# A change to a kernel

A Trainium2 kernel in raw Bass. Each change is traced through the code before it is run; then its result is given, and at the end why.

## The inputs

From the reference program:

~~~python
D_MODEL = 1024
BATCH = 1
SEQ = 256
DEPTH = 2
HEAD_DIM = 64
N_HEAD_SLOTS = D_MODEL // HEAD_DIM
MIX_WIDTH = N_HEAD_SLOTS * HEAD_DIM
HEADS_PER_MIXER = N_HEAD_SLOTS // 2
KV_HEADS = 2
GROUP = HEADS_PER_MIXER // KV_HEADS
HQ = HEADS_PER_MIXER * HEAD_DIM
KVW = KV_HEADS * HEAD_DIM
Q_BLOCK = 128
NSA_CMP_LEN = 32
NSA_CMP_STRIDE = 16
NSA_SEL_LEN = 64
NSA_SEL_TOP = 8
NSA_WINDOW = 512
NSA_FORCE = 1e4
SWA_WINDOW = 128
MOBA_BLOCK = 256
MOBA_TOP = 3
MOBA_Q_CHUNK = 32
REL_BUCKETS = 32
REL_MAX_DIST = 128
D_FF = ((8 * D_MODEL // 3 + 255) // 256) * 256
RMS_EPS = 1e-6
NEG = -1e30
AB_WIDTH = HQ + 6 * KVW + 3 * HEADS_PER_MIXER + HQ + 2 * KVW
CD_WIDTH = HQ + 2 * KVW + 3 * HQ
N_EVEN = (DEPTH + 1) // 2
N_ODD = DEPTH // 2
DEPTH_2 = 1
MIX_WIDTH_2 = D_MODEL
D_CONV = MIX_WIDTH_2 // 2
D_SSM = MIX_WIDTH_2 - D_CONV
CONV_HEAD_DIM = 64
CONV_HEADS = D_CONV // CONV_HEAD_DIM
CONV_WIDTH = 3
SSM_GROUP_CH = 16
SSM_GROUPS = D_SSM // SSM_GROUP_CH
SSM_STATE = 64
N_MOD = 9
def setup_inputs(seed=0):
    out = dict(first_inputs(seed))
    for name, value in second_inputs(seed + 1).items():
        if name != "x":
            out[name + "_2"] = value
    return out
def setup_inputs(seed=0):
    import zlib
    import numpy as np
    out = dict(_drawn_inputs(seed))
    spreads = {}
    factors = {'swa_sinks': 8.0,
     'b_mod_2': 3.171,
     'ffn1_norm_2': 8.0,
     'mix_norm_2': 3.829,
     'lambda_re_2': 64.0,
     'lambda_im_2': 29.6,
     'log_dt_2': 40.12,
     'ssm_b_re_2': 42.832,
     'ssm_b_im_2': 39.384,
     'ssm_c_re_2': 44.232,
     'ssm_c_im_2': 34.904,
     'glu_b_2': 56.613,
     'out_norm_conv_2': 35.513,
     'out_norm_ssm_2': 32.341,
     'ffn2_norm_2': 8.0}
    for name, (base, spread) in spreads.items():
        noise = np.random.default_rng([zlib.crc32(name.encode()), seed]).standard_normal(out[name].shape)
        drawn = base * np.exp(spread * noise) if base else spread * noise
        out[name] = __import__('jax').numpy.asarray(drawn.astype(out[name].dtype))
    for name, factor in factors.items():
        out[name] = (out[name] * factor).astype(out[name].dtype)
    return out
~~~

## The kernel

This version passes the check below. Parts that the changes do not touch are left out, as marked.

~~~python
import math
from contextlib import ExitStack
import numpy as np
import concourse.bass as bass
from concourse import mybir
NEG = -1e30
RAW, HL, AHEAD = 5, 6, 4
COLS, HALF = 2048, 1024
WORK0, NWORK = 4, 4
WIDE = ("f3",)
LNEXP = "natural_log_exp_and_others"
def small_items():
# ... lines 13 to 25 left out
def stream_plan():
    def mods(first, n):
        return [("mod", 2 * first + i) for i in range(2 * n)]
    def ws(name, n):
        return [("w", (name, i)) for i in range(n)]
# ... lines 31 to 37 left out
    def weave(main, extra, tail=5, head=0):
        out, e = [], list(extra)
        for i, x in enumerate(main):
            out.append(x)
            want = min(len(extra), max(0, i + 1 - head) * len(extra) // (len(main) - tail - head))
# ... lines 43 to 53 stand in the diff
    plan += weave(ffn("f2"), mods(32, 8), 5, 4)
    plan += ws("in2", 8) + ws("glu", 1) + ws("o2", 4)
    plan += weave(ffn("f3"), mods(40, 2), 16, 4)
    return plan
# ... lines 58 to 62 left out
    def up(self, *events, by=1):
        self.n += by
        for ev in events:
            self.value[ev] = self.n
        return self.sem, by
    def at(self, event):
        return self.sem, self.value.get(event, 1) if Tally.counting else self.value[event]
    def now(self):
        return self.sem, self.n
# ... lines 72 to 77 left out
    def wait_ge(self, sem, v):
        if v > self.met.get(id(sem), 0):
            self.met[id(sem)] = v
            self.e.wait_ge(sem, v)
class Banks:
# ... lines 83 to 86 left out
        self.idle, self.bank, self.before, self.holder = list(range(self.n)), {}, {}, {}
    def take(self, key):
        i = self.idle.pop(0)
        self.bank[key], self.before[key], self.holder[i] = i, self.holder.get(i), key
        return i
    def give(self, key):
        self.idle.append(self.bank[key])
class Walk:
    def __init__(self, plan, units, where, order):
        self.plan, self.units, self.where, self.order = plan, units, where, order
        self.at_unit = {u: n for n, u in enumerate(units)}
        self.place = sorted(self.at_unit[u] for u in order)
        self.load, self.unit, self.freed, self.hl = 0, 0, set(), set()
# ... lines 100 to 103 left out
    def catch_up(self, n, ahead=0):
        a = self.unit
        while self.unit < min(n + 1 + ahead, len(self.units)):
            j, h = self.units[self.unit]
            s = self.order.get((j, h))
            if j >= self.load or (s is not None and s >= HL and s - HL not in self.hl):
                assert self.unit > n
                break
            if h == 1:
                self.freed.add(j)
                self.more()
            self.unit += 1
        return self.units[a:self.unit]
    def weight(self, key, half, ahead=AHEAD):
        j = self.where[key]
        n = self.at_unit[j, half]
        if self.plan[j][0] == "raw":
            return self.catch_up(n)
        return self.catch_up(n, self.place[min(self.order[j, half] + ahead, len(self.place) - 1)] - n)
# ... lines 123 to 129 left out
    def spare(self, n):
        a = self.unit
        for _ in range(n):
            if self.unit < len(self.units) and self.plan[self.units[self.unit][0]][0] == "mod":
                self.catch_up(self.unit - 1, 1)
        return self.units[a:self.unit]
    def mods(self, col, ahead=2):
        last = max(i for i, p in enumerate(self.plan) if p[0] == "mod" and 2 * p[1] < col)
        return self.catch_up(self.at_unit[last, 1], ahead)
def build(nc, xT, small, vecs, ssm, consts, firsts, WS, scratch, gates_out, out):
# ... lines 140 to 142 left out
    O = mybir.AluOpType
    F = mybir.ActivationFunctionType
    X_AX = mybir.AxisListType.X
    so, sw = offsets(small_items())
    co, cw = offsets(const_items())
    fo, fw = offsets(first_items())
    plan = stream_plan()
# ... lines 150 to 155 stand in the diff
            return ctx.enter_context(nc.sbuf_tensor(name, shape, dt))
        def tally(name):
            return Tally(nc, ctx, name)
        PS = ctx.enter_context(nc.psum_tensor("PS", [128, 8, 512], fp32))
        SM = sb("SM", [128, sw])
        CN = sb("CN", [128, cw])
        rawt = sb("raw", [128, RAW, COLS])
# ... lines 163 to 165 left out
        TMP = sb("TMP", [128, 8, 256])
        SQ = sb("SQ", [128, 8, 256])
        HB = sb("HB", [128, 2, 8, 256], f32r)
        HH, HLo = HB[:, 0], HB[:, 1]
# ... lines 170 to 173 left out
        MV = sb("MV", [128, 168])
        AV = sb("AV", [128, 8])
# ... lines 176 to 178 left out
        RS = sb("RS", [128, 4, 256])
# ... lines 180 to 182 left out
        SC = sb("SC", [128, 13312])
# ... lines 184 to 186 left out
        P, A, D, G = tally("pe_done"), tally("act_done"), tally("dve_done"), tally("pool_done")
        IN = [tally(f"chunk{i}") for i in range(RAW)]
        SMALL, XIN, FIRST, CONST = tally("small_in"), tally("x_in"), tally("first_in"), tally("const_in")
# ... lines 190 to 194 left out
        banks = Banks(NWORK)
        HF, SIL = [FB[:, o:o + 512].rearrange("p (a n) -> p a n", a=2) for o in (0, 512)]
        def S(n):
            o, w = so[n]
            return SM[:, o:o + w]
# ... lines 200 to 204 left out
        def bank(key):
            return PS[:, WORK0 + banks.bank[key], :]
# ... lines 207 to 210 left out
        def turned(k):
            return PS[:, k % 4, k // 4 * 256:k // 4 * 256 + 256]
# ... lines 213 to 224 left out
        def flat(a):
            return a.rearrange("p a b -> p (a b)")
# ... lines 227 to 237 left out
        FMT = SC[:, 0:3328].rearrange("p (t n) -> p t n", t=13)
        VT = SC[:, 3328:4608].rearrange("p (q n) -> p q n", q=2)
# ... lines 240 to 261 left out
        H2 = [(HH[:, k, :], HLo[:, k, :]) for k in range(8)]
# ... lines 263 to 278 left out
        def dense(q0, ktile, vcol, bh, b, gate=None, sink=False, last=True):
# ... lines 280 to 288 left out
        dt_, th, n_, r_, s1, c1, cs, sn = Wv[0:8]
# ... lines 290 to 317 left out
        def pe(e):
# ... lines 319 to 326 left out
            def take(key):
                i = banks.take(key)
                last = banks.before[key]
                if last is not None and last[0] != "idle":
                    w.wait_ge(*freed(last))
                return PS[:, WORK0 + i, :]
# ... lines 333 to 347 left out
            def mods(col):
                walk.mods(col)
            def weight(key, half):
                walk.weight(key, half)
                w.wait_ge(*D.at(("lo", order[where[key], half])))
                return split(key, half)
            def used(key, half):
                walk.done(key, half)
                return "unit", order[where[key], half]
            def mm3(o, wt, src, k, start, stop, tag):
                w.wait_ge(*A.at(("hh", tag, k)))
                mm(o, wt[0], src[0], start, False)
                mm(o, wt[1], src[0], False, False)
                w.wait_ge(*D.at(("hlo", tag, k)))
                return mm(o, wt[0], src[1], False, stop)
            def linear_fm(key, src, tag, kt, nt, prs=None):
                for pr in prs or range(nt // 2):
                    ps = take((key, pr))
                    for h in range(2):
                        half, t = (2 * pr + h) * 2 // nt, (2 * pr + h) % (nt // 2)
                        wt = [x.rearrange("p (t k n) -> p t k n", t=nt // 2, k=kt) for x in weight(key, half)]
                        for k in range(kt):
                            i = mm3(ps[:, h * 256:(h + 1) * 256], [x[:, t, k, :] for x in wt], src[k], k,
                                    h == 0 and k == 0, k == kt - 1, tag)
                        evs = [used(key, half)] if nt == 2 or h == 1 else []
                        i.then_inc(*P.up(("lin", key, pr), *evs))
                    banks.give((key, pr))
            def linear_tm(o, key, half, ks, wt, start, stop):
                for qt in range(2):
                    for k in ks:
                        l = [x[:, qt * 128:qt * 128 + 128] for x in H2[k]]
                        x = [y[:, k - ks[0], :] for y in wt]
                        mm(o(qt), l[0], x[0], start and qt == 0 and k == ks[0], False)
                        mm(o(qt), l[1], x[0], False, False)
                        i = mm(o(qt), l[0], x[1], False, stop and k == ks[-1])
                i.then_inc(*P.up(("lin", key, half), used(key, half)))
            def keys_values(key, between=()):
                ps = take((key, 0))
                wt = [x.rearrange("p (k n) -> p k n", k=8) for x in weight(key, 0)]
                for k in range(8):
                    i = mm3(ps[:, 0:256], [x[:, k, :] for x in wt], H2[k], k, k == 0, k == 7, key[0])
                i.then_inc(*P.up(used(key, 0)))
                for f, g in between:
                    f(g)
                wt = [x.rearrange("p (k n) -> p k n", k=8) for x in weight(key, 1)]
                linear_tm(lambda qt: ps[:, 256 + qt * 128:384 + qt * 128], key, 1, range(8), wt, False, True)
                banks.give((key, 0))
            def values_only(key, between=()):
                ps = take((key, 0))
                for half in range(2):
                    for f, g in between if half else ():
                        f(g)
                    wt = [x.rearrange("p (k n) -> p k n", k=4) for x in weight(key, half)]
                    linear_tm(lambda qt: ps[:, qt * 256:qt * 256 + 256], key, half, range(4 * half, 4 * half + 4), wt,
                              half == 0, half == 1)
                banks.give((key, 0))
# ... lines 404 to 415 left out
            def linear_out(name, ks):
                for k in ks:
                    key = (name, k // 2)
                    wt = weight(key, k % 2)
                    w.wait_ge(*A.at(("hh", name, k)))
                    w.wait_ge(*D.at(("hlo", name, k)))
                    rows(name, (HH, HLo), k, wt, k == 0, k == 7, [used(key, k % 2)])
            def total(ps, k, tag, first, last):
                w.wait_ge(*D.at(("total", tag, k)))
                x = mm(ps[:, 0:256], means2[:, :], SQ[:, k, :], first, last)
# ... lines 426 to 433 stand in the diff
                    if tag == "ab":
                        w.wait_ge(*XIN.at("in"))
                        w.wait_ge(*CONST.at("in"))
                    elif qt:
                        busy_wide(fill[1])
                    for k in range(8):
                        if tag != "ab" and k % 4 == 0:
                            w.wait_ge(*D.at(("x", tag, qt, k // 4)))
                        e.transpose(turned(k)[:, qt * 128:qt * 128 + 128], X[:, qt, k * 128:k * 128 + 128], C("ident"))
                for qt in range(2):
                    if qt and tag != "ab":
                        busy_wide(fill[2])
                    ps = take(("rb", tag, qt))
                    w.wait_ge(*D.at(("dg", tag, qt)))
                    mm(ps[:, 0:128], nones[:, :], dg[:, qt, :], True, True).then_inc(*P.up(("rb", tag, qt)))
# ... lines 449 to 451 left out
            def ffn(tag, slow, gcol):
                def down(j):
                    key = (tag, "dn", j // 2)
                    wt = weight(key, j % 2)
                    w.wait_ge(*D.at(("hdl", tag, j)))
                    rows(tag, (HDH, HDL), j % 3, wt, j == 0, j == 21, [("down", tag, j), used(key, j % 2)])
                for j in range(22):
# ... lines 459 to 461 left out
                    wt = [[x.rearrange("p (k n) -> p k n", k=8) for x in weight(key, 0)]]
# ... lines 463 to 467 left out
                    for g, k in turns:
# ... lines 469 to 477 left out
                        if k == 7:
                            i.then_inc(*P.up(("in", tag, j, g), used(key, g)))
# ... lines 480 to 499 left out
            def scores(tag, U_, p):
                pair = (2 * p, 2 * p + 1)
                ps = [take(("s", tag, i)) for i in pair]
                w.wait_ge(*A.at(("fm", tag) if tag == "cd" or p < 6 else "third"))
# ... lines 504 to 523 left out
            def pv(b, pr, g, o, l, r, stop):
                first = (b + pr // 2, g) not in opened
                opened.add((b + pr // 2, g))
                return mm(o, l, r, first, stop)
            def values(tag, U_, p):
                pair = (2 * p, 2 * p + 1)
                for i in pair:
                    w.wait_ge(*A.at(("free", ("t", tag, i))))
                nh, nk = U_[2 * p][9], U_[2 * p][8] + 1
                steps = [(n, kt) for n in range(0, nh, 2) for kt in range(nk)]
                for n, kt in steps:
                    for i in pair:
                        vcol, b, last, qt, h0 = [U_[i][x] for x in (2, 4, 7, 8, 10)]
                        g, pr = h0 // 4, (h0 + n) % 4
                        p4 = p_slot(tag, i).rearrange("p (h k n) -> p k h n", h=nh, k=nk)
                        x = pv(b, pr, g, o_ap(b, pr, g, qt), VT[:, kt, vcol + g * 64:vcol + g * 64 + 64],
                               p4[:, kt, n:n + 2, :], last and kt == nk - 1)
                        if (n, kt) == steps[-1]:
                            x.then_inc(*P.up(("v", tag, i)))
            def out_half(name, ks, qt, gives=1, begins=0):
                def half_ready(k):
                    wt = weight((name, k // 2), k % 2)
                    w.wait_ge(*A.at(("hh", name, k)))
                    w.wait_ge(*D.at(("hlo", name, 7 if qt or begins else max(k, 3))))
                    if begins and not qt:
                        w.wait_ge(*D.at(("hlo", name, 3)))
                    return wt
                ends = ks[-1] == 7 and qt == gives
                for k in ks[:-2] if ends else ks:
                    wt = half_ready(k)
                    rows(name, (HH, HLo), k, wt, k == begins, k == 7, [used((name, k // 2), k % 2)] if qt == gives else [],
                         (qt,))
                if ends:
                    wts = [half_ready(k) for k in ks[-2:]]
                    for h in range(2):
# ... lines 559 to 565 stand in the diff
                ps = take(("tab", q))
# ... lines 567 to 578 stand in the diff
                wt = [x.rearrange("p (k n) -> p k n", k=8) for x in weight(key, h)]
                if p == 4:
                    w.wait_ge(*A.at(("proj", "ab", 4)))
                if p == 5:
                    linear_tm(lambda qt: ps[:, 256 + qt * 128:384 + qt * 128], key, 1, range(8), wt, False, True)
                else:
                    for k in range(8):
                        i = mm3(ps[:, h * 256:(h + 1) * 256], [x[:, k, :] for x in wt], H2[k], k, h == 0 and k == 0,
                                k == 7, "ab")
                    i.then_inc(*P.up(used(key, h), *([("lin", key, 0)] if h else [])))
            ps = take("gates")
            w.wait_ge(*D.at("gatew"))
            for k in range(8):
                mm(ps[0:24, 0:256], wgh[:, k, :], HH[:, k, :], k == 0, False)
# ... lines 593 to 597 left out
            w.wait_ge(*A.at(("free", "gates")))
# ... lines 599 to 626 left out
            def cmp_scores(qt):
# ... lines 628 to 630 left out
                for h in range(4):
                    for g in range(2):
                        i = mm(ps[g][:, h * nk:(h + 1) * nk], FMT[g * 64:g * 64 + 64, h, qt * 128:qt * 128 + 128],
                               KC[g * 64:g * 64 + 64, 0:nk], h == 0, True)
                        if h == 3:
                            i.then_inc(*P.up(("cs", qt, g)))
                for g in range(2):
                    banks.give(("cs", qt, g))
            def cmp_turn(qt, hh):
# ... lines 640 to 645 left out
                x.then_inc(*P.up(("ct", qt, hh)))
# ... lines 647 to 841 left out
        def act(e):
            w = Waits(e)
            walk = Walk(plan, units, where, order)
            def fn(o, a, f, **k):
                return e.activation(o, a, f, **k)
            def high(us):
                for j, h in us:
                    if plan[j][0] == "w":
                        s = order[j, h]
                        w.wait_ge(*loaded(j))
                        if s >= HL:
                            w.wait_ge(*P.at(("unit", s - HL)))
                        fn(HI[:, s % HL, :], raw_half(j, h), F.Copy).then_inc(*A.up(("hi", s)))
            def use(key, half, ahead=AHEAD):
                high(walk.weight(key, half, ahead))
                walk.done(key, half)
# ... lines 858 to 876 left out
            def spread(tag):
                for qt in range(2):
                    w.wait_ge(*P.at(("rb", tag, qt)))
                    fn(RS[:, 3, qt * 128:qt * 128 + 128], bank(("rb", tag, qt))[:, 0:128], F.Copy) \
                        .then_inc(*A.up(("free", ("rb", tag, qt))))
            def roots(tag):
                for qt in range(2):
                    row_sums(tag, qt)
                    first_root(tag, qt, x_)
            def modulate(tag, sh, sc):
                high(walk.mods(sc + 8))
                if tag != "ab":
                    next_weights(tag, 3)
                    spread(tag)
                for k in range(8):
                    w.wait_ge(*D.at(("tmp", tag, k)))
                    fn(HH[:, k, :], TMP[:, k, :], F.Identity, bias=MV[:, sh + k:sh + k + 1]) \
                        .then_inc(*A.up(("hh", tag, k)))
                if tag != "ab":
                    next_weights(tag, 4)
# ... lines 897 to 900 left out
            def evacuate(key, dst, ev, scale=1.0):
                w.wait_ge(*P.at(("lin", key, 0)))
                fn(dst, bank((key, 0)), F.Copy, scale=scale).then_inc(*A.up(("free", (key, 0)), ev))
# ... lines 904 to 909 left out
            def values(key, dst, ev):
                w.wait_ge(*P.at(("lin", key, 1)))
                fn(VT[:, :, dst:dst + 256], bank((key, 0)).rearrange("p (q n) -> p q n", q=2), F.Copy) \
                    .then_inc(*A.up(("free", (key, 0)), ev))
# ... lines 914 to 941 left out
            def ffn(tag, slow, gcol):
                e.preload_act_table_set("silu_and_others")
                for j in range(22):
# ... lines 945 to 958 left out
                    if tag in WIDE and j > 0:
                        w.wait_ge(*P.at(("in", tag, j, 0)))
                        fn(SIL[:, j % 2, :], bank((key, 0))[:, 256:512], F.Copy).then_inc(*A.up(("part", tag, j, 0)))
# ... lines 962 to 966 left out
                        fn(HF[:, j % 2, :], bank((key, 1))[:, 256:512], F.Copy).then_inc(*A.up(("part", tag, j, 1)))
                    else:
                        w.wait_ge(*P.at(("in", tag, j, 1)))
                        fn(SIL[:, j % 2, :], bank((key, 0))[:, 0:256], F.Silu).then_inc(*A.up(("sil", tag, j)))
# ... lines 971 to 975 left out
                    fn(HDH[:, j % 3, :], HF[:, j % 2, :], F.Copy).then_inc(*A.up(("hdh", tag, j)))
# ... lines 977 to 981 left out
            def moved(tag, i):
# ... lines 983 to 985 left out
                fn(p_slot(tag, i), bank(("t", tag, i)), F.Copy).then_inc(*A.up(("free", ("t", tag, i))))
            def exps(tag, i, q0, ktile, vcol, bh, b, gate, sink, last, qt, nh, h0):
# ... lines 988 to 993 left out
                for n in range(nh):
                    fn(s3[:, n, :], s3[:, n, :], F.Exp, scale=-1.0, bias=m[:, n:n + 1], accum_out=sm[:, n:n + 1]) \
                        .then_inc(*A.up(("e", tag, i)))
            e.dma_start(X[:, :, :], xT).then_inc(*XIN.up("in", by=16))
# ... lines 998 to 1017 stand in the diff
                    for hp in range(2):
# ... lines 1019 to 1027 stand in the diff
                if p in (1, 3):
                    w.wait_ge(*P.at(("lin", ("ab", 4 + p // 2), 0)))
                    fn(flat(FMT[:, p + 3:p + 5, :]), ps, F.Copy, scale=0.125).then_inc(*A.up(("proj", "ab", 4 + p // 2)))
                if p == 5:
                    w.wait_ge(*P.at(("lin", ("ab", 6), 1)))
                    fn(FMT[:, 12, :], ps[:, 0:256], F.Copy).then_inc(*A.up())
                    fn(VT[:, :, 256:384], ps[:, 256:512].rearrange("p (q n) -> p q n", q=2), F.Copy) \
                        .then_inc(*A.up("third"))
            w.wait_ge(*P.at("gates"))
            fn(ge, bank("gates")[0:24, 0:256], F.Exp, scale=-1.0).then_inc(*A.up(("free", "gates")))
            def cmp_keys():
                high(walk.weight(("cmp", 0), 0))
                w.wait_ge(*P.at("ck"))
                fn(kt1, bank("ck")[0:64, 15:30], F.Copy).then_inc(*A.up("kt1"))
                fn(KC[0:64, :], bank("ck")[0:64, 0:15], F.Copy).then_inc(*A.up(("free", "ck")))
            def cmp_values():
                walk.done(("cmp", 0), 0)
                w.wait_ge(*P.at("cv"))
                fn(KC[64:128, :], bank("cv")[64:128, 128:143], F.Copy).then_inc(*A.up("kc"))
                fn(VC[0:15, :], bank("cv")[0:15, 0:128], F.Copy).then_inc(*A.up(("free", "cv"), "vc"))
# ... lines 1048 to 1051 left out
            def cmp_turn(qt, hh):
                nk = 7 if qt == 0 else 15
                CT = flat(TMP[:, 4 * qt:4 * qt + 4, :]).rearrange("p (h n) -> p h n", h=8)
                w.wait_ge(*P.at(("ct", qt, hh)))
                fn(flat(CT[0:nk, hh * 4:hh * 4 + 4, :]), bank(("ct", qt, hh))[0:nk, :], F.Copy) \
                    .then_inc(*A.up(("free", ("ct", qt, hh))))
# ... lines 1058 to 1060 left out
            for p in range(9):
                for i in (2 * p, 2 * p + 1):
                    if p > 1:
                        moved("ab", i - 4)
                for i in (2 * p, 2 * p + 1):
# ... lines 1066 to 1076 stand in the diff
            moved("ab", 14)
            moved("ab", 15)
            high(walk.catch_up(walk.unit - 1, 1))
            moved("ab", 16)
            moved("ab", 17)
            use(("abo", 0), 0)
            use(("abo", 0), 1)
            for i in (2, 3):
                w.wait_ge(*P.at(("v", "ab", 11 + 2 * i)))
                out_parts("abo", i)
            e.preload_act_table_set(LNEXP)
            linear_out("abo", range(2, 8))
            add_normed("f0", "abo", True)
            modulate("f0", 24, 32)
            def angles(j):
                if j == 10:
                    w.wait_ge(*D.at("angle"))
                    fn(s1, r_, F.Sin, scale=0.5).then_inc(*A.up("sin"))
# ... lines 1095 to 1104 left out
            def stick_scores(g):
# ... lines 1106 to 1109 left out
                fn(af, af, F.Exp, scale=-1.0).then_inc(*A.up())
                w.wait_ge(*A.now())
                fn(af, af, F.Ln, bias=1.0).then_inc(*A.up(("sl", g)))
# ... lines 1113 to 1162 left out
            def turn(j):
                if j in (5, 6, 9, 10, 13, 14, 17, 18):
                    n, c = (j - 5) // 4, (j - 5) % 4
                    w.wait_ge(*P.at(("turn", n, c)))
                    fn(BT[:, c, n].rearrange("p u s -> p (u s)"), bank(("turn", n, c)), F.Copy) \
                        .then_inc(*A.up(("free", ("turn", n, c)), "bt"))
            def lags(j):
                if j == 0:
                    w.wait_ge(*SSMIN.at("c"))
                    fn(CL[:, 0, :, 0, :], CRAW[:, 0], F.Copy).then_inc(*A.up())
                    fn(CL[:, 1, :, 0, :], CRAW[:, 1], F.Copy, scale=-1.0).then_inc(*A.up("c0"))
                if j == 12:
                    w.wait_ge(*P.at("kk"))
                    w.wait_ge(*G.at("kt0"))
                    for b in range(4):
                        rows = slice(32 * b, 32 * b + 32)
                        fn(KT[rows, :, 0:3, rows], bank("kk")[rows, 0:384].rearrange("p (u l n) -> p u l n", u=4, l=3),
                           F.Copy).then_inc(*A.up(("free", "kk"), "kk"))
# ... lines 1181 to 1186 left out
            for n in range(2):
                use(("in2", n), 0)
                use(("in2", n), 1)
                w.wait_ge(*P.at(("lin", ("in2", n), 0)))
                fn(U4[:, 2 * n:2 * n + 2].rearrange("p t j m -> p t m j"),
                   bank((("in2", n), 0)).rearrange("p (t m j) -> p t m j", t=2, j=4), F.Copy) \
                    .then_inc(*A.up(("free", (("in2", n), 0)), "u" if n else "u0"))
# ... lines 1194 to 1203 left out
            for j in range(4):
                w.wait_ge(*A.at(("ge", j)))
                if j == 3:
                    w.wait_ge(*P.at(("lin", ("in2", 7), 0)))
                fn(G2[j][0], GE[:, j, :], F.Copy).then_inc(*A.up(("hh", "glu", j)))
# ... lines 1209 to 1215 left out
            for pr in range(2):
                use(("glu", 0), pr)
                w.wait_ge(*P.at(("lin", ("glu", 0), pr)))
                for h in range(2):
                    j = 2 * pr + h
                    fn(Y[:, j, :], bank((("glu", 0), pr))[:, h * 256:(h + 1) * 256], F.Sigmoid,
                       bias=S("glub")[:, j:j + 1]).then_inc(*A.up(("sig", j), ("free", (("glu", 0), pr))))
# ... lines 1223 to 1226 left out
            for j in range(4):
                w.wait_ge(*D.at(("yn", j)))
                w.wait_ge(*P.at(("lin", ("glu", 0), 1)))
# ... lines 1230 to 1232 left out
            roots("f3")
            modulate("f3", 144, 152)
            ffn("f3", lambda j: None, 160)
            roots("end")
        def dve(e):
            w = Waits(e)
# ... lines 1239 to 1245 stand in the diff
                if m >= 48:
                    w.wait_ge(*A.at("cact"))
                e.tensor_tensor_reduce(x, x, CB[:, :], 1.0, S("mb")[:, c:c + 1], O.mult, O.add, MV[:, c:c + 1]) \
                    .then_inc(*D.up(("col", c)))
            def low(us):
                for j, h in us:
                    if plan[j][0] == "mod":
                        gemv(j, plan[j][1], h)
                    elif plan[j][0] == "w":
                        s = order[j, h]
                        w.wait_ge(*A.at(("hi", s)))
                        e.tensor_tensor(LO[:, s % HL, :], raw_half(j, h), HI[:, s % HL, :].bitcast(fp32),
                                        O.subtract).then_inc(*D.up(("lo", s)))
            def use(key, half, ahead=AHEAD):
                low(walk.weight(key, half, ahead))
                walk.done(key, half)
            def mods(col):
                low(walk.mods(col))
            def root(tag, slot):
                r, q, ps = RS[:, slot, :], RS[:, 2, :], bank(("xs", tag))
                w.wait_ge(*A.at(("rexp", tag)))
                e.scalar_tensor_tensor(q, ps[:, 0:256], 1e-6, r, O.add, O.mult).then_inc(*D.up(("free", ("xs", tag))))
# ... lines 1268 to 1290 left out
            def factors(tag, sc, gain, ahead=2):
                low(walk.mods(sc + 8, ahead))
                w.wait_ge(*D.now())
                e.scalar_tensor_tensor(AV[:, :], MV[:, sc:sc + 8], 1.0, gain, O.add, O.mult).then_inc(*D.up(("av", tag)))
            def spread(tag, qt):
                row_root(tag, qt)
                w.wait_ge(*CONST.at("in"))
                e.tensor_scalar(dg[:, qt, :], C("ident"), r_n[:, qt:qt + 1], 0.5, O.mult, O.mult) \
                    .then_inc(*D.up(("dg", tag, qt)))
            def roots(tag):
                for qt in range(2):
                    mean(tag, qt, x_)
                    spread(tag, qt)
            def modulate(tag, sh):
                w.wait_ge(*D.now())
                def rest(k):
                    w.wait_ge(*A.at(("hh", tag, k)))
                    e.scalar_tensor_tensor(HLo[:, k, :], TMP[:, k, :], MV[:, sh + k:sh + k + 1],
                                           HH[:, k, :].bitcast(fp32), O.add, O.subtract).then_inc(*D.up(("hlo", tag, k)))
                for k in range(8):
                    w.wait_ge(*A.at(("free", ("rb", tag, 1))))
                    e.scalar_tensor_tensor(TMP[:, k, :], turned(k), AV[:, k:k + 1], RS[:, 3, :], O.mult, O.mult) \
                        .then_inc(*D.up(("tmp", tag, k)))
                    if tag == "ab" and k == 1:
                        low(walk.catch_up(walk.unit - 1, 1))
                    if k:
                        rest(k - 1)
                rest(7)
                if tag != "ab":
                    next_weights(tag, 4)
            def gate(tag, gcol, f, g):
                w.wait_ge(*D.now())
                if g is None:
                    e.tensor_scalar(GV[:, :], MV[:, gcol:gcol + 8], f, None, O.mult).then_inc(*D.up(("gv", tag)))
                else:
                    e.scalar_tensor_tensor(GV[:, :], MV[:, gcol:gcol + 8], f, g, O.mult, O.mult) \
                        .then_inc(*D.up(("gv", tag)))
# ... lines 1328 to 1389 left out
            def ffn(tag, later, steps, after, row):
                for j in range(22):
# ... lines 1392 to 1404 left out
                    if tag in WIDE and j > 0:
                        for g, o in enumerate((SIL[:, j % 2, :], HF[:, j % 2, :])):
                            w.wait_ge(*A.at(("part", tag, j, g)))
                            e.tensor_tensor(o, o, bank((key, g))[:, 0:256], O.add) \
                                .then_inc(*D.up(("free", (key, g)), ("sum", tag, j, g)))
# ... lines 1410 to 1414 left out
                    else:
                        w.wait_ge(*A.at(("sil", tag, j)))
                        e.tensor_tensor(HF[:, j % 2, :], SIL[:, j % 2, :], bank((key, 0))[:, 256:512], O.mult) \
                            .then_inc(*D.up(("hf", tag, j), ("free", (key, 0))))
# ... lines 1419 to 1430 left out
            def scaled(tag, U_, p):
                pair = (2 * p, 2 * p + 1)
                gate, sink, qt, nh, h0 = [U_[2 * p][x] for x in (5, 6, 8, 9, 10)]
# ... lines 1434 to 1441 left out
                if gate is not None:
                    e.tensor_tensor(gg, gg, gate_pairs[:, qt, :, h0:h0 + nh, gate], O.mult).then_inc(*D.up())
# ... lines 1444 to 1453 left out
            def biased(tag, i, q0, ktile, vcol, bh, b, gate, sink, last, qt, nh, h0):
# ... lines 1455 to 1458 left out
                w.wait_ge(*SKEW[bh // 8].at("bias"))
# ... lines 1460 to 1462 left out
                for n in range(nh):
                    e.tensor_tensor_reduce(s3[:, n, :], bank(("s", tag, i))[:, n * kw:(n + 1) * kw],
                                           reverse(BI[:, bh + h0 + n, 0:kw]), -1.0,
                                           nsink[:, h0 + n:h0 + n + 1] if sink else eps[:, 1:2], O.add, O.min, m[:, n:n + 1]) \
                        .then_inc(*D.up(("free", ("s", tag, i)), ("m", tag, i)))
# ... lines 1468 to 1485 stand in the diff
            e.tensor_scalar(GT, bank("gates2")[:, 0:48], 1.0, None, O.add).then_inc(*D.up(("free", "gates2")))
# ... lines 1487 to 1493 stand in the diff
                m = c_slot(qt)[:, 0:8]
                for g in range(2):
                    w.wait_ge(*P.at(("cs", qt, g)))
                    e.tensor_tensor(s3[:, 4 * g:4 * g + 4], bank(("cs", qt, g))[:, 0:4 * nk].rearrange("p (h k) -> p h k", h=4),
                                    reverse(BI[:, 4 * g:4 * g + 4, 0:16 * (nk - 1) + 1:16]), O.add) \
                        .then_inc(*D.up(("free", ("cs", qt, g))))
# ... lines 1500 to 1502 left out
                e.tensor_tensor(s3, s3, m.unsqueeze(2).to_broadcast([128, 8, nk]), O.subtract) \
# ... lines 1504 to 1519 left out
            def cmp_chunk():
                low(walk.weight(("cmp", 0), 0))
            compressed = {1: [cmp_chunk], 2: [lambda: walk.done(("cmp", 0), 0)],
                          3: [lambda: cmp_bias(0)], 4: [lambda: cmp_scale(0), lambda: cmp_bias(1)],
                          5: [lambda: cmp_scale(1)]}
            for p in range(9):
                for i in (2 * p, 2 * p + 1):
                    biased("ab", i, *AB[i])
                if p > 0:
# ... lines 1529 to 1539 stand in the diff
            low(walk.catch_up(walk.unit - 1, 1))
            use(("abo", 0), 0)
            use(("abo", 0), 1)
            out_parts("abo", 2)
            out_parts("abo", 3)
            linear_out("abo", range(2, 8))
            add_normed("f0", "abo", 32, S("nw")[:, 16:24], True)
            modulate("f0", 24)
# ... lines 1548 to 1631 left out
                    e.tensor_tensor(zm[:, i, :], zm[:, i, :], bank(("sc", g, i))[:, 0:384], O.add) \
                        .then_inc(*D.up(("free", ("sc", g, i)), ("sz", g, i)))
            def unit(f, i):
# ... lines 1635 to 1751 left out
                e.tensor_tensor(z, x, bank((key, 0)), O.mult).then_inc(*D.up(("free", (key, 0))))
# ... lines 1753 to 1777 left out
            for j in range(4):
                w.wait_ge(*A.at(("hh", "glu", j)))
                e.tensor_tensor(G2[j][1], GE[:, j, :], G2[j][0].bitcast(fp32), O.subtract) \
                    .then_inc(*D.up(("hlo", "glu", j)))
# ... lines 1782 to 1819 left out
        def pool(e):
# ... lines 1821 to 1829 left out
            def skewed(hh):
                skh = bass.AP(scratch.tensor, hh * 8 * 384, [[1, 128], [384, 8], [1, 256]])
                e.dma_start(BI[:, 8 * hh:8 * hh + 8, :], skh).then_inc(*SKEW[hh].up("bias", by=16))
            e.memset(zeros[:, :], 0.0).then_inc(*G.up("zeros"))
            e.memset(means2[:, :], 1.0 / 512).then_inc(*G.up())
            e.memset(eps[:, 0:1], 1e-6).then_inc(*G.up())
            e.memset(eps[:, 1:2], 3e38).then_inc(*G.up())
            e.memset(nones[:, :], -1.0).then_inc(*G.up("consts"))
            for q in range(2):
# ... lines 1839 to 1845 stand in the diff
            w.wait_ge(*DUPED.at("in"))
            for s in range(2):
                for hp in range(2):
                    rows = slice(hp * 64, hp * 64 + 64)
# ... lines 1850 to 1852 left out
            w.wait_ge(*A.at(("fm", "ab")))
            skewed(1)
            gate_row("f0")
            gate_row("cd")
            w.wait_ge(*D.at(("col", 95)))
# ... lines 1858 to 1882 left out
            w.wait_ge(*D.at(("hlo", "f1", 7)))
            e.memset(TR[:, :, 0:1], 1.0).then_inc(*G.up())
            e.memset(TI[:, :, 0:1], 0.0).then_inc(*G.up())
            e.tensor_copy(pr, cs).then_inc(*G.up())
# ... lines 1887 to 1908 left out
        def sp(e):
            w = Waits(e)
            e.dma_start(CB[:, :], vecs[0:1, :].to_broadcast([128, 1024])).then_inc(*CIN.up("c", by=16))
            e.dma_start(SM[:, :], small).then_inc(*SMALL.up("in", by=16))
            for j, p in enumerate(plan):
# ... lines 1914 to 1920 stand in the diff
                        w.wait_ge(*P.at("cmp_used"))
                e.dma_start(rawt[:, j % RAW, :], WS[j]).then_inc(*IN[j % RAW].up(j, by=16))
            for qt in range(2):
                for h in range(2):
# ... lines 1925 to 1928 left out
        def restart():
            banks.restart()
            for t in (P, A, D, G, *IN, SMALL, XIN, CIN, C2IN, FIN, ROWOUT, ROWIN, FIRST, CONST, TABOUT, *SKEW, DUPED, SSMIN, OUT):
                t.n = 0
        Tally.counting = True
        for engine in (pe, act, dve, pool, sp):
# ... lines 1935 to 1953 left out
def shape_constants():
    co, cw = offsets(const_items())
    fo, fw = offsets(first_items())
    out, first = np.zeros((128, cw), np.float32), np.zeros((33, fw), np.float32)
# ... lines 1958 to 1980 left out
def kernel(**inputs):
# ... lines 1982 to 1985 left out
    def col(v):
        return np.reshape(v, (-1, 128)).T
    def fm(w):
        k = w.shape[0] // 128
        return w.reshape(k, 128, -1).transpose(1, 0, 2).reshape(128, -1)
# ... lines 1991 to 1994 left out
    plan = stream_plan()
    WS = np.zeros((len(plan), 128, COLS), f32)
    mod_w = f["mod_w"].reshape(4, 1024, 3072)
    w2 = f["w_mod_2"][0]
    ab = f["w_in_ab"][0]
    cd = f["w_in_cd"][0]
    abo, cdo = f["w_out_ab"][0], f["w_out_cd"][0]
    abo = np.concatenate([abo[pairs], abo[512 + pairs]])
    cdo = np.concatenate([cdo[pairs], cdo[512:]])
    in2 = f["w_in_2"][0]
    ff = {"f0": (f["ffn_w_in"][0][:, :2816], f["ffn_w_in"][0][:, 2816:], f["ffn_w_out"][0]),
# ... lines 2006 to 2008 left out
    r = np.r_
    abc = [r[512:640, 640:768, 768:896, 1024:1152], pairs, 1304 + pairs, r[1816:1944, 1944:2072, 896:1024, 1152:1280]]
    cdc = [pairs, r[768:1280], r[1280:1792], r[1792:2304], r[512:640, 640:768]]
# ... lines 2012 to 2022 stand in the diff
            m = {"abo": abo, "cdo": cdo, "o2": f["w_out_2"][0]}[key[0]]
            a = fm(m[key[1] * 256:key[1] * 256 + 256])
        elif key[0] == "glu":
            a = tiles(f["glu_w_2"][0])
        elif key[0] == "cmp":
            s = np.stack([f["nsa_cmp_wk"][0], f["nsa_cmp_wv"][0]]).reshape(2, 16, 2, 64, 64)
            a = s.transpose(2, 3, 0, 1, 4).reshape(128, 2048)
        elif key[1] == "in":
            g, u, _ = ff[key[0]]
            c = slice(key[2] * 128, key[2] * 128 + 128)
            a = tiles(np.concatenate([g[:, c], u[:, c]], 1))
        else:
            a = fm(ff[key[0]][2][key[2] * 256:key[2] * 256 + 256])
        WS[j] = a
# ... lines 2037 to 2080 left out
~~~

## The check

Each version is built for the chip and then run in the instruction-level simulator with its race detector on. The run must end, and the outputs must be finite and agree with the reference within bounds. A version can fail by a data race, a semaphore race, a deadlock, NaN or inf, wrong values, a read of memory that it has not written, or a refusal by the build. The simulator fills memory that was never written with NaN and refuses most reads of bytes that still belong to an earlier tile. The race detector takes semaphore waits and drains, with what follows from them, as order. Queue order serves between TensorE's matmuls and transposes, except in the row-tile case below; on another engine it does not order a compute instruction's write after an earlier compute instruction's read, whatever the distance. It also counts as data races, when nothing orders them, two engines on one PSUM bank and 32-partition quadrant, reads included; two matmuls from different row tiles of one tiling mode into one bank and quadrant; and two Pool instructions in which different Q7 cores both read or both write the same 16 partitions, the cores being counted from each operand's start partition. A wait on an engine's compute instruction covers its earlier compute instructions. Most reads of SBUF or PSUM bytes last written under another tensor's name are refused, padding included.

## Change 1, to the kernel above

~~~diff
--- before.py
+++ after.py
@@ -43,11 +43,13 @@
             while len(extra) - len(e) < want:
                 out.append(e.pop(0))
         return out + e
-    plan = mods(0, 4)
+    plan = []
     am = mods(4, 6)
-    plan += weave([("w", ("ab", i)) for i in (0, 1, 2, 3, 7)], am[:6], 0)
+    for i in range(4):
+        plan += mods(i, 1) + [("w", ("ab", i))]
+    plan += [("w", ("ab", 7))]
     third = [("w", ("ab", i)) for i in (4, 5, 6)]
-    plan += [third[0], am[6], ("raw", ("cmp", 0)), am[7], third[1], am[8], third[2]] + am[9:] + ws("abo", 4)
+    plan += [third[0], am[0], ("raw", ("cmp", 0)), am[1], third[1], am[2], am[3], third[2]] + am[4:] + ws("abo", 4)
     plan += weave(ffn("f0"), mods(10, 10))
     plan += weave(ws("cd", 9), mods(20, 4), 0) + [("w", ("cdo", i)) for i in (2, 0, 1, 3)]
     plan += weave(ffn("f1"), mods(24, 8), 5, 4)
@@ -150,6 +152,9 @@
     where = {p[1]: i for i, p in enumerate(plan) if p[0] != "mod"}
     units = [(j, h) for j, p in enumerate(plan) for h in range(1 if p[0] == "raw" else 2)]
     order = {u: n for n, u in enumerate(u for u in units if plan[u[0]][0] == "w")}
+    mod_at = {p[1]: i for i, p in enumerate(plan) if p[0] == "mod"}
+    def mod_col(m, t):
+        return (m if t else 8 + m) if m < 8 else 2 * m + t
     ctx = ExitStack()
     with ctx:
         def sb(name, shape, dt=fp32):
@@ -426,8 +431,8 @@
                 if last:
                     x.then_inc(*P.up(("sum", tag)))
             def modulate(tag, sc, fill=(0, 0, 0, 0)):
-                mods(sc + 8)
                 if tag != "ab":
+                    mods(sc + 8)
                     busy_wide(fill[0])
                     w.wait_ge(*D.at(("gy", tag, 3)))
                 for qt in range(2):
@@ -559,7 +564,6 @@
                         for k, wt in zip(ks[-2:], wts):
                             rows(name, (HH, HLo), k, wt, k == begins, k == 7,
                                  [used((name, k // 2), k % 2)] if h else [], (qt,), (h,))
-            walk.catch_up(walk.at_unit[3, 1])
             w.wait_ge(*SMALL.at("in"))
             w.wait_ge(*FIRST.at("in"))
             for q, oh in enumerate(("ohA", "ohB")):
@@ -567,12 +571,23 @@
                 mm(ps[0:8, 0:384], tab[0:33, 8 * q:8 * q + 8], FI(oh)[0:33, :], True, True) \
                     .then_inc(*P.up(("tab", q)))
                 banks.give(("tab", q))
-            walk.catch_up(walk.at_unit[4, 1])
             w.wait_ge(*G.at("consts"))
             modulate("ab", 8)
-            for n in range(4):
-                linear_fm(("ab", n), H2, "ab", 8, 2)
-            values_only(("ab", 7))
+            ps = [take(("first", b)) for b in range(4)]
+            for k in range(8):
+                key, half = ("ab", k // 2), k % 2
+                wt = [x.rearrange("p (t n) -> p t n", t=8) for x in weight(key, half)]
+                for t in range(8):
+                    i = mm3(ps[t // 2][:, t % 2 * 256:t % 2 * 256 + 256], [x[:, t, :] for x in wt], H2[k], k,
+                            k == 0 and t % 2 == 0, k == 7, "ab")
+                    if t == 7 or (k == 7 and t % 2):
+                        i.then_inc(*P.up(*([("first", t // 2)] if k == 7 else []), *([used(key, half)] if t == 7 else [])))
+            for b in range(4):
+                banks.give(("first", b))
+            for half in range(2):
+                wt = [x.rearrange("p (k n) -> p k n", k=4) for x in weight(("ab", 7), half)]
+                linear_tm(lambda qt: PS[:, 0, qt * 256:qt * 256 + 256], ("ab", 7), half, range(4 * half, 4 * half + 4), wt,
+                          half == 0, half == 1)
             def third_set(p):
                 key, h = ("ab", 4 + p // 2), p % 2
                 ps = PS[:, 2 + p // 2 % 2, :]
@@ -998,20 +1013,25 @@
             e.dma_start(SC[0:33, 10752:10752 + fw], firsts).then_inc(*FIRST.up("in", by=16))
             e.dma_start(CN[:, :], consts).then_inc(*CONST.up("in", by=16))
             e.preload_act_table_set(LNEXP)
-            high(walk.catch_up(walk.at_unit[3, 1]))
-            w.wait_ge(*SMALL.at("in"))
+            roots("ab")
+            spread("ab")
             for q in range(2):
                 w.wait_ge(*P.at(("tab", q)))
                 fn(vbs[q], bank(("tab", q))[0:8, 0:384], F.Copy).then_inc(*A.up(("free", ("tab", q))))
-            roots("ab")
-            spread("ab")
-            high(walk.catch_up(walk.at_unit[4, 1]))
-            modulate("ab", 0, 8)
+            for k in range(8):
+                high(walk.catch_up(walk.at_unit[mod_at[k], 1]))
+                if k % 2:
+                    for half in range(2):
+                        use(("ab", k // 2), half, 0)
+                w.wait_ge(*D.at(("tmp", "ab", k)))
+                fn(HH[:, k, :], TMP[:, k, :], F.Identity, bias=MV[:, k:k + 1]).then_inc(*A.up(("hh", "ab", k)))
             fn(HDH[:, 0, 0:192], S("gate"), F.Copy).then_inc(*A.up("gatew"))
+            use(("ab", 7), 0, 2)
+            use(("ab", 7), 1, 2)
             for n, i in enumerate((4, 5, 0, 1)):
-                use(("ab", n), 0)
-                use(("ab", n), 1)
-                evacuate(("ab", n), flat(FMT[:, 2 * i:2 * i + 2, :]), ("proj", "ab", n), 0.125 if i < 4 else 1.0)
+                w.wait_ge(*P.at(("first", n)))
+                fn(flat(FMT[:, 2 * i:2 * i + 2, :]), bank(("first", n)), F.Copy, scale=0.125 if i < 4 else 1.0) \
+                    .then_inc(*A.up(("proj", "ab", n), ("free", ("first", n))))
                 if n == 0:
                     w.wait_ge(*TABOUT.at(1))
                     w.wait_ge(*A.at(("proj", "ab", 0)))
@@ -1019,9 +1039,8 @@
                         for g in range(2):
                             e.dma_start(DUP[hp * 64:hp * 64 + 64, :, g, :], FMT[g * 64:g * 64 + 64, 8:10, :]) \
                                 .then_inc(*DUPED.up("in", by=16))
-            use(("ab", 7), 0, 2)
-            use(("ab", 7), 1, 2)
-            values(("ab", 7), 0, ("fm", "ab"))
+            w.wait_ge(*P.at(("lin", ("ab", 7), 1)))
+            fn(VT[:, :, 0:256], PS[:, 0, :].rearrange("p (q n) -> p q n", q=2), F.Copy).then_inc(*A.up(("fm", "ab")))
             def third_set(p):
                 use(("ab", 4 + p // 2), p % 2, min(2, 5 - p))
                 ps = PS[:, 2 + p // 2 % 2, :]
@@ -1066,11 +1085,11 @@
                     exps("ab", i, *AB[i])
                 if p < 6:
                     third_set(p)
-                high(walk.spare(2))
+                high(walk.spare(2 if p < 4 else 3))
                 for f in compressed.get(p, ()):
                     f()
-                if 5 < p < 8:
-                    high(walk.catch_up(walk.unit - 1, 1))
+                if p > 6:
+                    high(walk.weight(("abo", 0), p - 7, 0))
             w.wait_ge(*P.at(("v", "ab", 11)))
             out_parts("abo", 0)
             out_parts("abo", 1)
@@ -1239,7 +1258,7 @@
             walk = Walk(plan, units, where, order)
             def gemv(j, m, t):
                 x = rawt[:, j % RAW, t * 1024:t * 1024 + 1024]
-                c = 2 * m + t
+                c = mod_col(m, t)
                 w.wait_ge(*loaded(j))
                 w.wait_ge(*SMALL.at("in"))
                 w.wait_ge(*CIN.at("c"))
@@ -1468,18 +1487,31 @@
                 if sink:
                     w.wait_ge(*D.now())
                     e.tensor_tensor(ex, S("sink")[:, h0:h0 + nh], m, O.add).then_inc(*D.up(("m", tag, i)))
-            low(walk.catch_up(walk.at_unit[3, 1]))
             roots("ab")
-            low(walk.catch_up(walk.at_unit[7, 1]))
-            factors("ab", 8, S("nw")[:, 0:8], 0)
-            modulate("ab", 0)
+            w.wait_ge(*SMALL.at("in"))
             e.tensor_scalar(nsink, S("sink"), -1.0, None, O.mult).then_inc(*D.up())
+            def first_low(k):
+                w.wait_ge(*A.at(("hh", "ab", k)))
+                e.scalar_tensor_tensor(HLo[:, k, :], TMP[:, k, :], MV[:, k:k + 1], HH[:, k, :].bitcast(fp32), O.add,
+                                       O.subtract).then_inc(*D.up(("hlo", "ab", k)))
+            w.wait_ge(*A.at(("free", ("rb", "ab", 1))))
+            for k in range(8):
+                low(walk.catch_up(walk.at_unit[mod_at[k], 1]))
+                w.wait_ge(*D.now())
+                e.scalar_tensor_tensor(AV[:, k:k + 1], MV[:, 8 + k:9 + k], 1.0, S("nw")[:, k:k + 1], O.add, O.mult) \
+                    .then_inc(*D.up())
+                w.wait_ge(*D.now())
+                e.scalar_tensor_tensor(TMP[:, k, :], turned(k), AV[:, k:k + 1], RS[:, 3, :], O.mult, O.mult) \
+                    .then_inc(*D.up(("tmp", "ab", k)))
+                if k:
+                    first_low(k - 1)
+                if k % 2:
+                    for half in range(2):
+                        use(("ab", k // 2), half, 0)
+            first_low(7)
             w.wait_ge(*A.at("gatew"))
             e.tensor_tensor(HDL[:, 0, 0:192], S("gate"), HDH[:, 0, 0:192].bitcast(fp32), O.subtract) \
                 .then_inc(*D.up("gatew"))
-            for n in range(4):
-                use(("ab", n), 0)
-                use(("ab", n), 1)
             use(("ab", 7), 0, 2)
             use(("ab", 7), 1, 1)
             w.wait_ge(*P.at("gates2"))
@@ -1487,7 +1519,6 @@
             w.wait_ge(*D.now())
             e.reciprocal(GT, GT).then_inc(*D.up())
             w.wait_ge(*D.now())
-            gate("f0", 16, -0.5, S("nw")[:, 8:16])
             def cmp_bias(qt):
                 nk = 7 if qt == 0 else 15
                 s3 = CP[:, qt, 0:8 * nk].rearrange("p (h k) -> p h k", h=8)
@@ -1529,11 +1560,13 @@
                     scaled("ab", AB, p - 1)
                 if p < 6:
                     use(("ab", 4 + p // 2), p % 2, min(1, 5 - p))
-                low(walk.spare(2))
+                low(walk.spare(2 if p < 4 else 3))
                 for f in compressed.get(p, ()):
                     f()
-                if 6 < p:
-                    low(walk.catch_up(walk.unit - 1, 1))
+                if p == 6:
+                    gate("f0", 16, -0.5, S("nw")[:, 8:16])
+                if p == 8:
+                    low(walk.weight(("abo", 0), 0, 0))
             scaled("ab", AB, 8)
             out_parts("abo", 0)
             out_parts("abo", 1)
@@ -1839,7 +1872,7 @@
                 w.wait_ge(*A.at(("free", ("tab", q))))
                 e.dma_start(scratch[8 * q:8 * q + 8, :], vbs[q]).then_inc(*TABOUT.up(q, by=16))
             w.wait_ge(*TABOUT.at(1))
-            w.wait_ge(*D.at(("hlo", "ab", 7)))
+            w.wait_ge(*D.at(("hlo", "ab", 4)))
             skewed(0)
             pe2 = S("pe").unsqueeze(2).unsqueeze(3).to_broadcast([128, 16, 2, 15])
             w.wait_ge(*SMALL.at("in"))
@@ -1914,7 +1947,7 @@
                 if j >= RAW:
                     kind, key = plan[j - RAW]
                     if kind == "mod":
-                        w.wait_ge(*D.at(("col", 2 * key + 1)))
+                        w.wait_ge(*D.at(("col", mod_col(key, 1))))
                     elif kind == "w":
                         w.wait_ge(*D.at(("lo", order[j - RAW, 1])))
                     else:
@@ -2012,11 +2045,15 @@
     i2c = [r[1536:2048], r[512:1024], r[1024:1536], r[0:512]]
     for j, (kind, key) in enumerate(plan):
         if kind == "mod":
-            a = mod_w[key // 12][:, (key % 12) * 256:(key % 12) * 256 + 256] if key < 48 \
+            a = mod_w[0][:, r[1024 + key * 128:1152 + key * 128, key * 128:key * 128 + 128]] if key < 8 \
+                else mod_w[key // 12][:, (key % 12) * 256:(key % 12) * 256 + 256] if key < 48 \
                 else w2[:, (key - 48) * 256:(key - 48) * 256 + 256]
             a = a.T.reshape(2, 128, 1024).transpose(1, 0, 2).reshape(128, -1)
         elif key[0] in ("ab", "cd", "in2"):
             m, cs = {"ab": (ab, abc), "cd": (cd, cdc), "in2": (in2, i2c)}[key[0]]
+            if key[0] == "ab" and key[1] < 4:
+                WS[j] = fm(m[key[1] * 256:key[1] * 256 + 256][:, np.concatenate(cs)[:1024]])
+                continue
             a = m[:, np.concatenate(cs)[key[1] * 256:key[1] * 256 + 256]]
             a = fm(a) if key in (("ab", 7), ("cd", 6), ("cd", 7)) else tiles(a)
         elif key[0] in ("abo", "cdo", "o2"):
~~~

### Trace

1. Hunks in order.
- Plan: mods 0–7 interleave with ab0–ab3, then ab7; the third set is re-spaced.
- `mod_at`, `mod_col`: mod m<8 yields column 8+m, then m.
- PE `modulate`: no `mods` for "ab".
- PE: four "first" banks, k outermost; ab7 goes to `PS[:, 0]`.
- ACT: roots and spread before the tab copies; per-k `hh`; `first` copies; VT from bank 0.
- ACT tail: `spare(3)` and `("abo", 0)` at p=7, 8.
- DVE: gemv column; per-k AV, TMP, HLo; `nsink` earlier; `gate("f0")` at p=6; `spare(3)`.
- Pool waits for hlo 4 instead of 7; SP uses `mod_col`.
- Host: permuted mod columns; row-chunk layout for ab0–3.

2. Plan indices. `mods(i, 1)` gives two entries. So j=0,1 are m0,m1; 2 ab0; 3,4 m2,m3; 5 ab1; 6,7 m4,m5; 8 ab2; 9,10 m6,m7; 11 ab3; 12 ab7; 13 ab4; 14 m8; 15 cmp; 16 m9; 17 ab5; 18,19 m10,m11; 20 ab6; 21–28 m12–m19; 29–32 abo. Every mod 0–19 appears once. Weight order: ab0 0,1; ab3 6,7; ab7 8,9; ab4 10,11; ab5 12,13; ab6 14,15; abo0 16,17.

3. Host data. For key<8, `r[1024 + key * 128:..., key * 128:...]` puts the scale chunk in half 0 and the shift chunk in half 1. gemv writes c=8+m for t=0 and c=m for t=1, and the bias `S("mb")[:, c:c+1]` follows c. They agree. `fm` of 256 rows by 1024 columns gives [128, 2·1024]; half h is row chunk 2i+h, and PE reads it with k//2, k%2. Column tile t equals old key t//2, half t%2, as the output slice `ps[t // 2][:, t % 2 * 256:...]` says. Closed.

4. Accumulation flags. Does the second half of a bank lose its sums? Start is set only at `k == 0 and t % 2 == 0`. The Trainium skill's PSUM page says such a matmul clears the whole bank's bits, and that a matmul without the flag overwrites where the bit is clear. The odd t at k=0 then overwrites its own columns, and k=1..7 add to both. No later start clears the bank. Closed.

5. Banks. PE takes tab0, tab1, rb0, rb1 in banks 4–7 before; four are idle if rb is given back in the left-out lines. `take` waits for each earlier holder's free event. ACT frees rb in `spread` and tab after it, none of which needs a "first" result. "gates" next waits for `("free", ("first", 0))`, which ACT now emits.

6. Bank 0. `turned(0)`, `turned(4)` live in bank 0 and DVE reads them. PE writes ab7 there only after its k=7 `mm3` waited for hlo 7, which follows tmp 7 on DVE. ACT reads bank 0 after `P.at(("lin", ("ab", 7), 1))`. The next writer, `values` through `o_ap`, comes after `scores`, which waits for `("fm", "ab")`. The third set uses banks 2, 3. Closed, as far as the left-out fillers allow.

7. First loop, DVE. Before k=0 it waits for `("free", ("rb", "ab", 1))`; ACT reached that after P rb1, which follows all transposes, so `turned(k)` is written. k=0: gemv m0 writes MV 8 and 0; D.now; AV 0; D.now; TMP 0. k=1: the same, then `first_low(0)` waits for hh 0, which ACT emitted after tmp 0. Then lo 0, 1 wait for hi 0, 1, which ACT emits before hh 1. hh k's bias column k precedes tmp k. k=7: lo 6 waits for hi 6, which waits for P unit 0 and thus hh 0, hlo 0 and lo 0. All are earlier. No cycle.

8. Raw slots. j=5 waits for `("col", mod_col(0, 1))`, column 0, the later of m0's two. j=7 waits for lo 1 (DVE k=1), j=10 for lo 3 (k=3), j=11 for column 4 (k=4), j=12 for column 5. Each is before the need: m7 at k=7 and ab3 at k=7. PE's walk looks ahead four but its s=6 needs 0 in `hl`, which `used` put there. Closed.

9. ab7. ACT `use(("ab", 7), 0, 2)` converts s=8, 9, 10 and waits for units 2–4; the next adds s=11 and unit 5. PE reaches units 2–5 with hh all issued and DVE's hlo independent of these. DVE's `gatew` wait is met before ACT's use. Closed.

10. ab6 is j=20 = 15+5, so its load waits for `P.at("cmp_used")`. Does a walk assert or stall? At p=2 ACT seeks s=14, finds j=20 not loaded and breaks; `assert self.unit > n` holds since s=12 is past. DVE releases cmp at p=2, then takes s=14 at p=3 with ahead 1. ACT's matching release is in `cmp_values`; its p is in left-out lines, but it must come at p≤2 for hi 14 at p=3. DVE's table, chunk at 1 and release at 2, mirrors `cmp_keys`/`cmp_values`. PE's cv product needs nothing from ACT's p=3 in printed lines. Probably closed, not proved.

11. Later mods. DVE: m8 at p=0, m9 at p=1, m10 at p=2, m11 at p=3, so MV 16–23 exist before `gate` at p=6, which waits D.now. `spare(3)` from p=4: m12 and half m13; p=5 through m14; p=6 through m15 and half m16; p=7 through m17; p=8 through half m19; then `weight(("abo", 0), 0, 0)` adds the rest and lo 16. ACT's hi 16 at p=7 needs j=29 loaded, so j=24 (m15) released: DVE p=6, which needs nothing from ACT p=7's conversion. hi 18 after the loop needs unit 12 and j=25, m16, finished at DVE p=7. Closed.

12. Pool. `gate_row("f0")` now waits longer if it waits for the gate; `skewed(1)` is ahead of it, and what follows is already behind `gate_row("cd")`. The earlier `skewed(0)` writes BI after hlo 4; BI's place is left out, so an alias with HLo chunks or TMP cannot be excluded. `DUPED.at` precedes Pool's next printed work, and follows `first` and so all hlo.

13. Removed waits. ACT's SMALL wait goes, but P tab follows PE's SMALL wait and comes before `S("gate")`. DVE waits SMALL before `nsink` and `nw`. `nsink`'s storage is left out. The first DVE read of constants in `spread` has its own CONST wait.

14. Nothing printed fails. The riskiest new access is ab7 in bank 0, closed by the hlo 7 wait before and `("fm", "ab")` after; the remaining doubt is the cmp slot ahead of ab6 and unseen aliases of BI and `nsink`. The forecast is a pass; a deadlock would be next.

Verdict before the run: it passes the check (chance of passing: 75 in 100).

### Result

The version passed the check. It also gave the right result on a Trainium2 chip.

## Why change 1 passed

A near version failed with a data race:

~~~text
RaceCondition: Single-core race (core 0)
READ(SM) without proper synchronization with prior op WRITE(SM) that updates small_in to 16, but this READ only waited on small_in >= 0. The prior op is SDMA packets on HWDGE queue of SP (qSPDynamicHW) engines 0,1,2,3,4,5,6,7,8,9,10,11,12,13,14,15 (#1 on engine 0).
Prior Instruction I-12816 :  SP DMACopy out=[dt.float32@SM_set:[[572, 128], [1, 572]]] in=[dt.float32@small_set:[[572, 128], [1, 572]]] queue=qSPDynamicHW mode=Copy oob_is_err=True cce_op=AluOpType.bypass single_packet=False ant_dge_precooked=True  update:S[small_in]+=16
[cut]
~~~

From that version to this one:

~~~diff
--- before.py
+++ after.py
@@ -1489,4 +1489,5 @@
                     e.tensor_tensor(ex, S("sink")[:, h0:h0 + nh], m, O.add).then_inc(*D.up(("m", tag, i)))
             roots("ab")
+            w.wait_ge(*SMALL.at("in"))
             e.tensor_scalar(nsink, S("sink"), -1.0, None, O.mult).then_inc(*D.up())
             def first_low(k):
~~~

The weak spot is the order of DVE's work after `roots("ab")`. Before the change, `low(walk.catch_up(walk.at_unit[3, 1]))` ran first. Its `gemv` calls hold `w.wait_ge(*SMALL.at("in"))`, so DVE had already waited for SM when `nsink` was computed from `S("sink")`. The change removes that call, and the first `gemv` now comes inside the k loop, after `nsink`. `S(n)` is a slice of SM, which SP fills by `e.dma_start(SM[:, :], small).then_inc(*SMALL.up("in", by=16))`.

The added `w.wait_ge(*SMALL.at("in"))` before `nsink` restores the order. The near version differs by that one line only. Its message names a READ(SM) that "only waited on small_in >= 0" against the SP copy that raises `small_in` to 16. The reading instruction is cut from the message, but the `nsink` `tensor_scalar` is the only printed DVE read of SM between the added line and the first `gemv`'s own SMALL wait.

The deciding rule is from the message and the DMA page: data has landed only once the full increment of 16 has been waited for. SMALL waits on PE and other engines do not reach DVE unless DVE waits on something that follows them. Reads in the left-out helpers under `roots` are not visible, but the run raised nothing there.

The trace in hindsight. The forecast was right. Step 13 decided it: "DVE waits SMALL before `nsink` and `nw`" is the very line the near version lacks, though step 14 ranked bank 0 as the riskier access. Steps 5, 6, 10 and 12 leaned on left-out lines: the giving back of the rb banks, the fillers, ACT's release of cmp, and where BI lies. Step 13 left the storage of `nsink` open. The pass settles these doubts for the simulator: no cmp stall and no alias that the detector refuses. The chip run gave the right result, which does not prove each order on the chip.

To carry over. When a change removes or delays a block that held an engine's first wait on a DMA's semaphore, find that engine's new first read of the loaded tensor and check that a full wait, or a wait on something that follows another engine's full wait, stands before it on that engine.
